# A change to a kernel

A Trainium2 kernel in raw Bass. Each change is traced through the code before it is run; then its result is given, and at the end why.

## The inputs

From the reference program:

~~~python
D_MODEL = 1024
BATCH = 1
SEQ = 256
DEPTH = 2
N_META = 16
DN_HEADS = 4
DN_DK = 128
DN_DV = 128
DN_KEY = DN_HEADS * DN_DK
DN_VAL = DN_HEADS * DN_DV
CONV_W = 4
CHUNK = 64
SA_HEADS = 8
SA_DH = 64
SA_W = SA_HEADS * SA_DH
IDX_HEADS = 8
IDX_DH = 64
K_MAX = 256
Q_BLOCK = 128
ROPE_THETA = 10000.0
MIX_W = DN_VAL + SA_W
N_GROUPS = 4
EXP_PER_GROUP = 8
N_EXPERTS = N_GROUPS * EXP_PER_GROUP
TOP_K_IN_GROUP = 2
D_EXPERT = 256
DEEPNORM_ALPHA = (2.0 * DEPTH) ** 0.25
DEEPNORM_BETA = (8.0 * DEPTH) ** -0.25
SPLIT_SIZES = (DN_KEY, DN_KEY, DN_VAL, DN_VAL, DN_HEADS, DN_HEADS,
               SA_W, SA_W, SA_W, IDX_HEADS * IDX_DH, IDX_DH, IDX_HEADS)
SPLIT_POINTS = tuple(int(s) for s in np.cumsum(SPLIT_SIZES)[:-1])
D_IN_PROJ = int(sum(SPLIT_SIZES))
VALUE_COLS = (2, 8)
F32 = jnp.float32
MEM_LEN = 256
NSA_HEADS = 8
NSA_GROUPS = 2
NSA_HEAD_DIM = 64
CMP_BLOCK = 32
CMP_STRIDE = 16
CMP_HIDDEN = 4 * NSA_HEAD_DIM
SEL_BLOCK = 64
N_SEL = 16
WINDOW = 512
GLA_HEADS = 4
def setup_inputs(seed=0):
    out = dict(first_inputs(seed))
    for name, value in second_inputs(seed + 1).items():
        if name != "x":
            out[name + "_2"] = value
    return out
def setup_inputs(seed=0):
    import zlib
    import numpy as np
    out = dict(_drawn_inputs(seed))
    spreads = {}
    factors = {'dn_norm_g': 5.228,
     'b_grp': 5.007,
     'b_rtr': 4.242,
     'ln_mix_2': 5.64,
     'b_merge_2': 8.0,
     'nsa_q_norm_2': 8.0,
     'nsa_k_norm_2': 8.0,
     'cmp_pe_2': 29.596,
     'gla_b_gate_2': 8.0,
     'gla_norm_2': 8.0,
     'mem_norm_2': 8.0,
     'mem_q_norm_2': 8.0,
     'mem_k_norm_2': 8.0,
     'ln_mlp_2': 3.414}
    for name, (base, spread) in spreads.items():
        noise = np.random.default_rng([zlib.crc32(name.encode()), seed]).standard_normal(out[name].shape)
        drawn = base * np.exp(spread * noise) if base else spread * noise
        out[name] = jnp.asarray(drawn.astype(out[name].dtype))
    for name, factor in factors.items():
        out[name] = (out[name] * factor).astype(out[name].dtype)
    return out
~~~

## The kernel

This version passes the check below. Parts that the changes do not touch are left out, as marked.

~~~python
from contextlib import ExitStack
import numpy as np
import concourse.bass as bass
from concourse import mybir
F32 = mybir.dt.float32
I32 = mybir.dt.int32
ALU = mybir.AluOpType
ACT = mybir.ActivationFunctionType
AX = mybir.AxisListType
P = 128
D = 1024
KT = D // P
# ... lines 13 to 15 left out
T = SEQ + N_META
TILES = [(0, 16), (16, 128), (144, 128)]
# ... lines 18 to 30 left out
class WeightRing:
# ... lines 32 to 37 left out
    def add(self, name, slot, dmas=1):
        before = self.last_in_slot[slot]
        self.in_slot[slot] += 16 * dmas
        self.chunks[name] = (slot, self.in_slot[slot], None if before is None else before + 1)
        self.last_in_slot[slot] = self.n
        self.n += 1
    def arrived(self, name):
        slot, value, _ = self.chunks[name]
        return self.loaded[slot], value
    def freed(self, name):
        before = self.chunks[name][2]
        return None if before is None else (self.used, before)
def constants():
    i = np.arange(P)
    c = {}
    c["ident"] = np.eye(P)
# ... lines 54 to 61 left out
    c["causal"] = np.stack([(t[None, :] <= (t0 + i)[:, None]) for t0, _ in TILES], 1)
# ... lines 63 to 74 left out
class Constants:
# ... lines 76 to 78 left out
    def load(self, names, done):
        for name in names:
            a = self.arrays[name]
            src = self.nc.inline_tensor(a, name="c_" + name + self.tag).ap()
            full = tuple(slice(None) for _ in a.shape)
            self.nc.sync.dma_start(self.buffers[name][full], src[full]).then_inc(done, 16)
    def others(self, names):
        return [name for name in self.arrays if name not in names]
def spare_products(nc, bank, stationary, moving, n):
    for _ in range(n):
        nc.tensor.matmul(bank[:, 0:512], stationary, moving, start=True, stop=True)
AHEAD = 3
def load_ahead(nc, m, A, l, chunks=range(AHEAD)):
    w_in = A["w_in"].rearrange("l (k p) n -> l p k n", p=P)
    for c in chunks:
# ... lines 94 to 121 stand in the diff
        who = taker[plan[n][0]]
        return (S["proj_by_act"] if who == "act" else S["proj_by_dve"]), sum(taker[p[0]] == who for p in plan[:n + 1])
    def on_sync(sp):
        pr = m.prm
        src = [(0, 48, A["conv_w"].rearrange("l j (t f) -> l (j t) f", f=P)[l]),
# ... lines 127 to 131 left out
        for r0, n, ap in src:
            sp.dma_start(pr[r0:r0 + n, :], ap).then_inc(S["params_loaded"], 16)
        bc = m.rows
        sp.dma_start(bc[:, 0:4], A["a_log"].rearrange("l (a n) -> l a n", a=1)[l].to_broadcast([P, 4])).then_inc(S["rows_loaded"], 16)
        sp.dma_start(bc[:, 4:8], A["dt_bias"].rearrange("l (a n) -> l a n", a=1)[l].to_broadcast([P, 4])).then_inc(S["rows_loaded"], 16)
        sp.dma_start(bc[:, 8:12], A["b_grp"].rearrange("l (a n) -> l a n", a=1)[l].to_broadcast([P, 4])).then_inc(S["rows_loaded"], 16)
        sp.dma_start(bc[:, 12:44], A["b_rtr"].rearrange("l (a n) -> l a n", a=1)[l].to_broadcast([P, 32])).then_inc(S["rows_loaded"], 16)
        for name, c0, n in (("w_grp", 0, 4), ("w_rtr", 4, 32)):
            sp.dma_start(m.w_route[:, :, c0:c0 + n],
                         A[name].rearrange("l (k p) n -> l p k n", p=P)[l]).then_inc(S["rows_loaded"], 16)
        def load(name):
            free = ring.freed(name)
            if free:
                sp.wait_ge(*free)
            slot = ring.chunks[name][0]
            done = ring.loaded[slot]
            w = W[:, slot, :].rearrange("p (k n) -> p k n", k=KT)
            if name[:3] == "out":
# ... lines 150 to 159 stand in the diff
                sp.dma_start(w[:, :, :], w_in[l, :, :, c0:c0 + 512]).then_inc(done, 16)
        def swap(r):
            x, landed = turned[r]
            w = x.shape[1]
            sp.wait_ge(S["rope_in"], landed)
            if r:
# ... lines 166 to 172 stand in the diff
        load("in5")
        swap(0)
        swap(1)
        load("in6")
        swap(2)
# ... lines 178 to 181 left out
    def on_tensor(pe):
        last_chunk = None
        for n, (kind, chunk, c0, idx) in enumerate(plan):
            if n == 2:
                pe.wait_ge(S["params_loaded"], 16 * 6)
                nc.tensor.transpose(ps[7][:, 0:81], m.prm[0:81, :], m.ident[0:81, 0:81]).then_inc(S["params_turned"], 1)
            yield projection_time(n)
            slot = ring.chunks[chunk][0]
            w = W[:, slot, :].rearrange("p (k n) -> p k n", k=KT)
            if chunk != last_chunk:
                if int(chunk[2:]) < AHEAD:
                    pe.wait_ge(m.ahead[int(chunk[2:])], l * 16 + 16)
                else:
                    pe.wait_ge(*ring.arrived(chunk))
            last_chunk = chunk
# ... lines 197 to 214 stand in the diff
        def silu(i):
            act.wait_ge(S["conv"], i + 1)
            nc.scalar.activation(m.qkvT[:, i, :], m.conv_out[:, i % 2, :], ACT.Silu).then_inc(S["conv_silu"], 1)
        for n, (kind, chunk, c0, idx) in enumerate(plan):
            if kind != "bai":
                yield projection_time(n) + 3.9
                act.wait_ge(S["proj"], n + 1)
                src = ps[n % 2]
                if kind == "conv":
                    if idx >= 3:
                        act.wait_ge(S["conv"], idx - 2)
                    nc.scalar.activation(m.xpad[:, idx % 3, 3:3 + T], src[:, 0:T], ACT.Copy).then_inc(S["proj_by_act"], 1)
# ... lines 227 to 235 stand in the diff
            if len(convs) > 1 or (convs and kind != "conv"):
                yield projection_time(n) + 4.0
                silu(convs.pop(0))
        assert not convs
    def on_vector(dve):
        yield 0
        dve.wait_ge(S["params_turned"], 1)
        nc.vector.tensor_copy(m.prmT[:, 0:81], ps[7][:, 0:81])
        dve.drain().then_inc(S["params_copied"], 1)
        for n, (kind, chunk, c0, idx) in enumerate(plan):
            if kind == "conv":
                yield projection_time(n) + 4.2
                dve.wait_ge(S["proj_by_act"], idx + 1)
                if idx >= 2:
                    dve.wait_ge(S["conv_silu"], idx - 1)
                y = m.conv_out[:, idx % 2, :]
                for j in range(4):
                    x = m.xpad[:, idx % 3, j:j + T]
                    wj = m.prmT[:, 12 * j + idx:12 * j + idx + 1]
                    if j == 0:
                        i = nc.vector.tensor_scalar(y, x, wj, None, ALU.mult)
                    else:
                        i = nc.vector.scalar_tensor_tensor(y, x, wj, y, ALU.mult, ALU.add)
                    if j < 3:
                        dve.drain()
                i.then_inc(S["conv"], 1)
# ... lines 262 to 275 stand in the diff
            nc.gpsimd.tensor_tensor(x, x, swapped, ALU.add)
            pool.drain().then_inc(S["rope_out"], 1)
    return on_sync, on_tensor, on_scalar, on_vector, on_gpsimd
DELTA_START = (66.5, 75.0, 104.0)
DELTA_STEPS = ((0.0, 4.0, 8.0, 12.0, 16.0, 4.0), (0.0, 4.0, 9.0, 14.0, 19.0, 9.0), (0.0, 4.0, 9.0, 14.0, 19.0, 9.0))
def delta_rule(nc, m, S, ctx):
    ps = m.ps
# ... lines 283 to 310 left out
    def steps(nt):
        return nt.bit_length() - 2
# ... lines 313 to 316 left out
    def end_time(c, k):
        return level_time(c, steps(TILES[c][1]) + 1) + k
    def earlier(c, extra):
        return sum(steps(TILES[b][1]) + extra for b in range(c % 2, c, 2))
    DONE = end_time(2, 12.0)
# ... lines 322 to 325 left out
    def on_tensor(pe):
        for j in range(8):
            yield norm_time(j)
            pe.wait_ge(S["d_squares"], j + 1)
            if j == 5:
                pe.wait_ge(S["params_copied"], 1)
# ... lines 332 to 334 left out
        streams = [chunk_on_tensor(pe, c, t0, n) for c, (t0, n) in enumerate(TILES)]
# ... lines 336 to 341 left out
    def chunk_on_tensor(pe, c, t0, n):
# ... lines 343 to 400 left out
        yield end_time(c, 3)
# ... lines 402 to 407 left out
        yield end_time(c, 6)
# ... lines 409 to 415 left out
    def on_scalar(act):
        for j in range(8):
            yield 4.0 * j + 9.0
            act.wait_ge(S["conv_silu"], j + 1)
# ... lines 420 to 422 left out
        nc.scalar.activation(gt[:, 0, :, :], m.bai[:, :, 0:4], ACT.Exp, scale=-1.0)
        nc.scalar.activation(gt[:, 1, 0, :], m.rows[:, 0:4], ACT.Exp)
# ... lines 425 to 434 left out
        yield from together([chunk_on_scalar(act, c, t0, n) for c, (t0, n) in enumerate(TILES)])
# ... lines 436 to 443 left out
    def chunk_on_scalar(act, c, t0, n):
# ... lines 445 to 455 left out
        nc.scalar.activation(b.AT[0:n, :, 0:n], b4(b.hi, n, n), ACT.Copy)
        q = earlier(c, 0)
        for v in range(1, steps(n) + 1):
            yield level_time(c, v + 0.25)
            act.wait_ge(S[f"d_LX{s}"], q + v)
            nc.scalar.activation(b.Pm[0:n, :, 0:n], b4(b.lo, n, n), ACT.Copy)
            act.drain().then_inc(S[f"d_P{s}"], 1)
        yield end_time(c, 1.5)
        act.wait_ge(S[f"d_wu{s}"], i)
        nc.scalar.activation(b.wT[:, :, 0:n], b4(b.lo, P, n), ACT.Copy)
# ... lines 466 to 472 stand in the diff
        yield end_time(c, 8)
        act.wait_ge(S[f"d_oS{s}"], i)
        nc.scalar.activation(oT[:, :, t0:t0 + n], b4(b.lo, P, n), ACT.Copy)
        act.drain().then_inc(S["d_oT"], 1)
    def on_vector(dve):
        yield 54.6
        dve.wait_ge(S["rows_loaded"], 16 * 6)
        a = m.bai[:, :, 4:8]
        nc.vector.tensor_tensor(gt[:, 2, :, :], a, m.rows[:, 4:8].unsqueeze(1).to_broadcast([P, 3, H]), ALU.add)
        nc.vector.memset(St[:, :, :], 0.0)
        nc.vector.tensor_scalar(m.bai[:, :, 0:4], m.bai[:, :, 0:4], -80.0, None, ALU.max)
# ... lines 484 to 502 left out
        yield from together([chunk_on_vector(dve, c, t0, n) for c, (t0, n) in enumerate(TILES)])
        yield DONE
        dve.wait_ge(S["d_z"], 1)
        nc.vector.tensor_scalar(m.zT[:, :, :], m.zT[:, :, :], m.prmT[:, 48:49], None, ALU.mult)
# ... lines 507 to 511 left out
        nc.vector.tensor_tensor(m.mixT[:, 0:4, :], oT[:, :, :], m.zT[:, :, :], ALU.mult)
# ... lines 513 to 587 left out
def sparse_attention(nc, m, S, ctx):
    ps = m.ps
# ... lines 590 to 607 left out
    assert TILES[0] == (0, M) and M <= TOP_K
# ... lines 609 to 618 left out
    def on_tensor(pe):
        for c in (1, 2):
            t0, n = TILES[c]
            ns = t0 + n
            for h in range(0, NH, 2):
                q = (c - 1) * NH + h
                yield RANK_START[c] + 1.2 * h
                if q == 0:
                    pe.wait_ge(S["rope_out"], 2)
# ... lines 628 to 630 left out
                for x in range(2):
                    nc.tensor.matmul(ps[6 + x][0:n, 0:ns], m.iqT[half(x), h // 2, t0:t0 + n], m.ikT[half(x), 0:ns],
                                     start=True, stop=True).then_inc(S["s_idx"], 1)
        for c in (1, 2):
            t0, n = TILES[c]
# ... lines 636 to 638 left out
            for h in range(0, NH, 2):
                q = a * NH + h
                yield at + pace(a) * h
                if q == 0:
                    pe.wait_ge(S["rope_out"], 4)
                    pe.wait_ge(S["s_rel"], 2 * NH)
                elif h == 0:
# ... lines 646 to 652 left out
            if a == 0:
# ... lines 654 to 656 left out
                    mm = nc.tensor.matmul(ps[6 + h % 2][0:M, h // 2 * M:h // 2 * M + M], m.sqT[half(h), h // 2, 0:M], m.skT[half(h), h // 2, 0:M], start=True, stop=True)
                mm.then_inc(S["s_short_logit"], 1)
                yield at + 17
                pe.wait_ge(S["s_short_prob"], 1)
                for h in range(NH):
# ... lines 662 to 668 stand in the diff
                mm.then_inc(S["s_short_pv"], 1)
            def turn(p):
                for x in range(2):
                    if p == 0 and x == 0:
                        pe.wait_ge(S["s_prob"], a + 1)
# ... lines 674 to 680 stand in the diff
                        mm = nc.tensor.transpose(turn_bank(a, x)[0:w, col:col + n], lg[0:n, 2 * p + x, s0:s0 + w], m.ident[0:n, 0:n])
                    if a or x:
# ... lines 683 to 689 stand in the diff
                    w = TILES[j][1]
                    for x in range(2):
                        h = 2 * p + x
                        mm = nc.tensor.matmul(ps[7][half(x), p * P:p * P + n], m.sv[0:w, j, h * 64:(h + 1) * 64],
                                              pT[0:w, x + 2 * (p % 2), j, 0:n], start=(j == 0), stop=(j == c))
# ... lines 695 to 703 left out
    def on_scalar(act):
        for c in (1, 2):
            t0, n = TILES[c]
# ... lines 707 to 714 left out
        for c in (1, 2):
            t0, n = TILES[c]
# ... lines 717 to 719 left out
            if a == 0:
                for h in range(NH):
                    yield at + pace(a) * h + 0.3
                    act.wait_ge(S["s_logit"], h + 1)
                    i = nc.scalar.activation(lg[0:n, h, 0:ns], ps[6 + h % 2][0:n, 0:ns], ACT.Copy, scale=0.125)
# ... lines 725 to 737 left out
            for h in range(NH):
                yield at + 18 + 0.5 * h
                nc.scalar.activation(lg[0:n, h, 0:ns], lg[0:n, h, 0:ns], ACT.Copy, scale=den[0:n, h:h + 1])
                if a == 0 and h == 1:
                    act.wait_ge(S["s_short_pT"], 1)
                    nc.scalar.activation(short[:, 1, :, :], ps[6][0:M, 0:NH * M].rearrange("s (h t) -> s h t", h=NH), ACT.Copy).then_inc(S["s_short_pT_sb"], 1)
                if a == 0 and h == 6:
                    act.wait_ge(S["s_short_pv"], 1)
                    nc.scalar.activation(m.mixT[:, 4:8, 0:M], ps[7][:, 0:4 * M].rearrange("p (h t) -> p h t", h=4), ACT.Copy).then_inc(S["s_short_out"], 1)
            act.drain().then_inc(S["s_prob"], 1)
            for p in range(NH // 2):
# ... lines 749 to 751 left out
                if a == 0:
                    act.wait_ge(S["s_pT"], turned(a, p))
                    nc.scalar.activation(pT[:, 2 * (p % 2):2 * (p % 2) + 2, 0:2, 0:n], ps[6][:, :].rearrange("p (j x t) -> p x j t", x=2, j=2)[:, :, :, 0:n],
                                         ACT.Copy).then_inc(S["s_pT_sb"], 1)
                else:
                    for x in range(2):
                        act.wait_ge(S["s_pT"], turned(a, p) - 1 + x)
                        nc.scalar.activation(pT[:, x + 2 * (p % 2), :, 0:n], turn_bank(a, x)[:, 0:3 * P].rearrange("p (j t) -> p j t", j=3)[:, :, 0:n],
                                             ACT.Copy).then_inc(S["s_pT_sb"], 1)
            yield at + 42
            act.wait_ge(S["s_pv"], 4 * a + 4)
            nc.scalar.activation(m.mixT[:, 4:8, t0:t0 + n], ps[7][:, :].rearrange("p (h t) -> p h t", h=4)[:, :, 0:n], ACT.Copy).then_inc(S["s_out"], 1)
# ... lines 764 to 854 left out
    while any(o is not None for o in order):
# ... lines 856 to 879 left out
def layer_norm_steps(nc, m, signals, banks, g0, b0):
    ready, centred_ready, mean, squares, var, rstd, scaled, done = signals
# ... lines 882 to 885 left out
        mm = nc.tensor.matmul(mean_bank[:, 0:T], m.mean_w[:, :], m.hT[:, k, :], start=(k == 0), stop=(k == KT - 1))
# ... lines 887 to 893 left out
    def on_scalar(act):
# ... lines 895 to 901 left out
        for k in range(KT):
            act.wait_ge(scaled, k + 1)
            nc.scalar.activation(m.hT[:, k, :], centred[:, k, :], ACT.Identity, bias=m.prmT[:, b0 + k:b0 + k + 1]).then_inc(done, 1)
    def on_vector(dve):
        dve.wait_ge(mean, 1)
        for k in range(KT):
            nc.vector.tensor_tensor(centred[:, k, :], m.hT[:, k, :], mean_bank[:, 0:T], ALU.subtract).then_inc(centred_ready, 1)
# ... lines 909 to 917 left out
def mix_and_route(nc, m, l, A, S):
    W, ring, ps = m.W, m.ring, m.ps
    with ExitStack() as ctx:
# ... lines 921 to 942 left out
        with nc.Block() as block:
            @block.sync
            def _(sp):
# ... lines 946 to 955 left out
                for c, slot in ((0, 2), (1, 0)):
                    assert ring.chunks[f"out{c}"][0] == slot
                    sp.wait_ge(ring.used, ring.last_in_slot[slot] + 1)
# ... lines 959 to 964 left out
            def _(pe):
# ... lines 966 to 986 left out
                def rows(q):
# ... lines 988 to 1027 left out
            def _(act):
                on_act(act)
                def copy_rows(q):
                    nt = TILES[q // 2][1]
                    act.wait_ge(S["r_rows"], q + 1)
                    rows = m.rowsH[0:nt, q // 2, :].rearrange("t (k p) -> t p k", k=KT)[:, 64 * (q % 2):64 * (q % 2) + 64, :]
                    nc.scalar.activation(rows, ps[q % 2][0:nt, :].rearrange("t (p k) -> t p k", k=KT), ACT.Copy).then_inc(S["r_rows_sb"], 1)
# ... lines 1035 to 1042 left out
            def _(dve):
                for n in range(KT):
                    dve.wait_ge(S["o_mm"], n + 1)
                    nc.vector.scalar_tensor_tensor(m.hT[:, n, :], m.hT[:, n, :], ALPHA, ps[n % 4][:, 0:T], ALU.mult, ALU.add).then_inc(S["o_added"], 1)
# ... lines 1047 to 1076 left out
                for s in range(2):
                    x = x8[:, :, 8 * s:8 * s + 8]
                    best, first, top = x8[:, :, 16:24], x8[:, :, 24 + 8 * s:32 + 8 * s], col[:, :, 2 + s:3 + s]
# ... lines 1080 to 1153 left out
def gather(nc, m, S, pe, count, halfway=None):
# ... lines 1155 to 1157 left out
        for c, (t0, nt) in enumerate(TILES):
# ... lines 1159 to 1164 left out
def experts(nc, m, l, A, S):
    ring, ps = m.ring, m.ps
    NB_ROW = MAX_GROUPS * BLOCKS_GROUP
    G = BLOCKS_GROUP
    with ExitStack() as ctx:
# ... lines 1170 to 1176 left out
        slot = sb("e_slot", [P, 1])
# ... lines 1178 to 1193 left out
        with nc.Block() as block:
# ... lines 1195 to 1340 left out
            def _(dve):
# ... lines 1342 to 1349 left out
                def gates_back():
                    for v in range(2):
                        nc.vector.scalar_tensor_tensor(back[:, 1 + v, :], m.token_row[:, v, :], slot[:, 0:1], m.token_row[:, 2 + v, :], ALU.is_equal, ALU.mult)
                    dve.drain()
                    nc.vector.tensor_tensor(back[:, 0, :], back[:, 1, :], back[:, 2, :], ALU.add)
                    nc.vector.tensor_scalar(slot[:, :], slot[:, :], float(P), None, ALU.add)
# ... lines 1356 to 1387 left out
                for c, (t0, nt) in enumerate(TILES):
                    nc.vector.tensor_tensor(spread[0:nt, c, :, :], m.ones[0:nt, :].unsqueeze(1).to_broadcast([nt, 4, P]),
                                            m.val[0:nt, c, :].unsqueeze(2).to_broadcast([nt, 4, P]), ALU.mult)
# ... lines 1391 to 1393 left out
                nc.vector.tensor_scalar(m.yT[:, :, :], m.hT[:, :, :], ALPHA, None, ALU.mult)
                nc.vector.tensor_scalar(slot[:, :], m.slot_id[:, :], -float(P), None, ALU.add)
# ... lines 1396 to 1416 left out
                add_parts(n + 1)
                gates_back()
                dve.drain().then_inc(S["e_back"], 1)
                for d in range(KT):
                    dve.wait_ge(S["e_part"], (n + 2) * KT + (d + 1))
# ... lines 1422 to 1428 stand in the diff
s_short_logit s_short_in s_short_exp s_short_prob s_short_pT s_short_pT_sb s_short_pv s_short_out
s_idx s_rel s_acc s_logit s_logit_sb s_max s_exp s_den s_prob s_pT s_pT_sb s_pv s_out
o_mm o_added n1_centred n1_mean n1_squares n1_var n1_rstd n1_scaled n1_done r_logitT r_logitT_sb r_logit r_exp_in r_exp r_masks r_rows r_rows_sb r_counts r_ranks r_nb r_starts r_ended r_spread r_token_row r_table
e_w1_ahead e_w1_free e_w3_free e_down_free e_w1_in e_w3_in e_down_in
e_sel e_gather0 e_gather1 e_hs0 e_hs1 e_w1_done e_w3_done e_sil e_hid e_turn e_hidT e_down e_y e_y_free e_back e_part n2_ready n2_centred n2_mean n2_squares n2_var n2_rstd n2_scaled n2_done""".split()
MIXING1 = SEMS1[:SEMS1.index("o_mm")]
EXPERTS1 = ["r_spread", "r_token_row"] + SEMS1[SEMS1.index("e_w1_ahead"):]
ROUTING1 = [name for name in SEMS1 if name not in MIXING1 and name not in EXPERTS1]
def clear(nc, signals):
    engines = (nc.sync, nc.vector, nc.scalar, nc.tensor, nc.gpsimd)
    for i, s in enumerate(signals):
        engines[i % len(engines)].sem_clear(s)
    nc.all_engine_barrier()
def first_block(nc, ps, xT, A, x, meta):
    with ExitStack() as ctx:
# ... lines 1444 to 1450 left out
        m.ps, m.xT = ps, xT
        constant = Constants(nc, ctx, C)
        K = constant.buffers
        m.ident, m.ones, m.mean_w, m.cum = K["ident"], K["ones"], K["mean_w"], K["cum"]
        m.incl, m.level0, m.levelsT = K["incl"], K["level0"], K["levelsT"]
        m.causal, m.cos, m.sin = K["causal"], K["cos"], K["sin"]
        m.rank4, m.rank8, m.before, m.count, m.slot_id = K["rank4"], K["rank8"], K["before"], K["count"], K["slot_id"]
# ... lines 1458 to 1460 left out
        m.rows = sb("rows", [P, 44])
        m.eps5 = sb("eps5", [P, 1])
        m.eps6 = sb("eps6", [P, 1])
        m.hT = sb("hT", [P, KT, T])
# ... lines 1465 to 1469 left out
        with nc.sbuf_tensor("x_tok", [P, 3, D], F32) as xt, nc.Block() as block:
            @block.sync
            def _(sp):
# ... lines 1473 to 1475 left out
                constant.load(["ident"], start)
                load_ahead(nc, m, A, 0, (0,))
                constant.load(constant.others(["ident"]), constants_in)
# ... lines 1479 to 1481 left out
            def _(pe):
                pe.wait_ge(start, 64)
                for k in range(KT):
                    if k >= 4:
                        pe.wait_ge(copied, k - 3)
                    for c, (t0, n) in enumerate(TILES):
                        mm = nc.tensor.transpose(m.ps[k % 4][:, t0:t0 + n], xt[0:n, c, k * P:(k + 1) * P], m.ident[0:n, 0:n])
                    mm.then_inc(turned, 1)
            @block.vector
            def _(dve):
                nc.vector.memset(m.eps5[:, :], 1e-5)
                nc.vector.memset(m.eps6[:, :], 1e-6)
                for k in range(KT):
                    dve.wait_ge(turned, k + 1)
# ... lines 1496 to 1502 stand in the diff
            with nc.sbuf_tensor("mixT", [P, 8, T], F32) as m.mixT:
                with ExitStack() as lay:
                    def lsb(name, shape):
                        return lay.enter_context(nc.sbuf_tensor(name, shape, F32))
                    m.qkvT = lsb("qkvT", [P, 12, T])
                    m.zT = lsb("zT", [P, 4, T])
                    m.bai = lsb("bai", [P, 3, 16])
                    m.sqT = lsb("sqT", [P, 4, T])
                    m.skT = lsb("skT", [P, 4, T])
# ... lines 1512 to 1517 stand in the diff
                    with nc.sbuf_tensor("conv_out", [P, 2, T], F32) as m.conv_out:
                        nc.vector.memset(m.xpad[:, :, 0:3], 0.0)
                        nc.vector.memset(m.bai[:, :, :], 0.0)
                        nc.vector.drain()
                        mixers(nc, m, l, A, S)
                with ExitStack() as lay:
                    def lsb(name, shape):
                        return lay.enter_context(nc.sbuf_tensor(name, shape, F32))
                    m.yT = lsb("yT", [P, KT, T])
                    m.rowsH = lsb("rowsH", [P, 3, D])
                    m.slot_of = lsb("slot_of", [P, 3, 2])
                    m.token_row = lsb("token_row", [P, 4, T])
                    m.pick = lsb("r_pick", [P, 3, 2, 32])
                    m.val = lsb("r_val", [P, 3, 4])
                    m.slot0 = lsb("r_slot0", [P, 32])
                    m.shift = lsb("r_shift", [P, 32])
                    m.Wd = lsb("e_Wd", [P, BLOCKS_GROUP, 2 * D])
                    m.w1_ahead = lsb("e_w1_ahead", [P, BLOCKS_GROUP, KT * DE])
                    m.sel = lsb("e_sel", [P, 3, P])
# ... lines 1537 to 1539 left out
        nc.vector.tensor_copy(m.xT[:, :, :], m.hT[:, :, N_META:T])
# ... lines 1541 to 1543 left out
NAMES1 = "w_in conv_w a_log dt_bias dn_norm_g w_out ln1_g ln1_b w_grp b_grp w_rtr b_rtr w1 w3 w2 ln2_g ln2_b".split()
S2 = SEQ
N_CMP = (SEQ - 32) // 16 + 1
HIDDEN = 4 * D
IN2 = dict(q=0, kc=512, vc=640, ks=768, vs=896, kw=1024, vw=1152, g=1280, gq=1304, gk=1560, gv=1816, gr=2328,
           glow=2840, mq=2856, merge=3368)
def constants2():
    i = np.arange(P)
    c = {"ident": np.eye(P), "mean_w": np.full((P, P), 1.0 / D), "mean128": np.full((P, P), 1.0 / P)}
# ... lines 1553 to 1582 left out
class Loads:
    def __init__(self, ring, items):
        self.ring, self.items, self.at = ring, items, 0
    def upto(self, sp, name):
        while True:
            n, dmas = self.items[self.at]
# ... lines 1589 to 1591 left out
            slot = self.ring.chunks[n][0]
            for dst, src in dmas:
                sp.dma_start(dst, src).then_inc(self.ring.loaded[slot], 16)
# ... lines 1595 to 1599 left out
def weights2(nc, m, l, A, ring):
    W = m.W
    w_in = A["w_in_2"].rearrange("l (k p) n -> l p k n", p=P)
# ... lines 1603 to 1612 left out
    for at, name in enumerate(CHUNKS2):
# ... lines 1614 to 1616 left out
        if name == "q":
            wq = W[:, s % 4, :].rearrange("p (k t a d) -> p k t a d", k=KT, t=4, a=2)
            dmas = [(wq[:, :, t, a, :], q_of[:, :, t, a, :]) for t in range(4) for a in range(2)]
        elif name == "nkw":
            dmas = [(view(KT)[:, :, 0:280], w_in[l, :, :, 1024:1304]), (view(KT)[:, :, 280:296], w_in[l, :, :, IN2["glow"]:IN2["glow"] + 16])]
        elif name in columns:
            dmas = [(view(KT), w_in[l, :, :, columns[name]:columns[name] + 512])]
        elif name == "br0":
            w = view(4)
            dmas = [(w[0:64, :, :], br0[l, 0, 0, :, :, :]), (w[64:128, :, :], br0[l, 0, 1, :, :, :])]
        else:
            kind, x = name[:-1], int(name[-1])
            if kind == "kv":
                dmas = []
            elif kind == "cmp":
                dmas = [(view(16), cmp1[l, x, :, :, :])]
            elif kind == "br":
                dmas = [(view(4), br[l, x, :, :, :])]
            elif kind == "wo":
                dmas = [(view(KT), w_out[l, :, :, 512 * x:512 * x + 512])]
            elif kind == "mu":
                dmas = [(view(KT), w_up[l, :, :, 512 * x:512 * x + 512])]
            else:
                dmas = [(view(4), w_down[l, x, :, :, :])]
# ... lines 1641 to 1668 left out
        def add(key, us, by):
            self.n[key] = len(self.t)
            self.t.append((self.t[-1][1] if self.t else 0.0,) * 2)
            self.t[-1] = (self.t[-1][0], self.t[-1][0] + us)
            made[by] += 1
            self.by.append(by)
            self.count.append(made[by])
# ... lines 1676 to 1718 left out
GATED_FIRST, GATED_UNIT = 45.0, 26.0
# ... lines 1720 to 1722 left out
def products(nc, m, l, A, S, loads):
    ring, ps, W, F = m.ring, m.ps, m.W, m.products
# ... lines 1725 to 1731 left out
    def bank(key):
        return ps[MOST[F.n[key] % 2]]
    def done(key):
# ... lines 1735 to 1746 left out
    def on_tensor(pe):
        def weights(chunk, k=KT):
            if chunk in ("kv0", "kv1"):
                pe.wait_ge(m.kv_ahead[int(chunk[2:])], l * 16 + 16)
            else:
                pe.wait_ge(*ring.arrived(chunk))
# ... lines 1753 to 1755 left out
        nc.tensor.transpose(ps[7][:, 0:87], m.prm[0:87, :], m.ident[0:87, 0:87]).then_inc(S["params_turned"], 1)
# ... lines 1757 to 1798 left out
        for chunk in ("gqk", "q"):
# ... lines 1800 to 1824 left out
        for chunk in ("gr", "mq"):
# ... lines 1826 to 1867 left out
    def on_scalar(act):
        yield 0
        for k in range(KT):
            nc.scalar.activation(m.hT[:, k, :], m.xT[:, k, :], ACT.Square).then_inc(S["p_sq"], 1)
# ... lines 1872 to 1876 left out
        def copy(key, dst, rows=P, cols=S2):
            act.wait_ge(S["f_mm"], done(key))
            nc.scalar.activation(dst, bank(key)[0:rows, 0:cols], ACT.Copy).then_inc(S["f_act"], 1)
# ... lines 1880 to 1913 left out
        def gate(b, n, dst):
            act.wait_ge(S["f_mm"], done(("gate", b, n)))
            nc.scalar.activation(dst, bank(("gate", b, n))[:, 0:S2], ACT.Tanh, bias=m.half[:, KT * b + n:KT * b + n + 1], scale=0.5).then_inc(S["f_act"], 1)
# ... lines 1917 to 1928 left out
    def on_vector(dve):
        yield 0
        dve.wait_ge(S["params_turned"], 1)
# ... lines 1932 to 1937 left out
        for k in range(KT):
            nc.vector.scalar_tensor_tensor(m.hT[:, k, :], m.xT[:, k, :], m.prmT[:, k:k + 1], m.rstd[:, :], ALU.mult, ALU.mult).then_inc(S["p_done"], 1)
        for x in range(2):
            yield F.end(("cmp", x))
            dve.wait_ge(S["f_mm"], done(("cmp", x)))
            nc.vector.tensor_copy(m.hid[:, x, :], bank(("cmp", x))[0:2 * N_CMP, 0:256]).then_inc(S["f_dve"], 1)
        def term(b, n, gate, out):
            dve.wait_ge(S["f_mm"], done(("branch", b, n)))
# ... lines 1946 to 1958 left out
        for n in range(KT):
            yield F.end(("wo", n))
            dve.wait_ge(S["f_mm"], done(("wo", n)))
            nc.vector.scalar_tensor_tensor(m.xT[:, n, :], bank(("wo", n))[:, 0:S2], 0.5, m.xT[:, n, :], ALU.mult, ALU.add).then_inc(S["f_dve"], 1)
# ... lines 1963 to 2005 left out
def heads2(nc, m, S, room):
    ps, F = m.ps, m.products
# ... lines 2008 to 2088 left out
    def on_vector(dve):
        for x in range(2):
            yield F.end("vc") + 4 + 1.5 * x
            dve.wait_ge(S["h_kk"], 64)
            for g in range(2):
                base = m.kk[:, x, g, 0:S2]
                src = bass.AP(base.tensor, base.offset, [list(base.ap[0]), [2, 16], [16, N_CMP]])
# ... lines 2096 to 2142 left out
def native_sparse(nc, m, S, ctx, room):
    ps, F = m.ps, m.products
# ... lines 2145 to 2214 left out
    def on_scalar(act):
# ... lines 2216 to 2219 left out
        for u, (c, x) in enumerate(UNITS):
# ... lines 2221 to 2239 left out
            nc.scalar.activation(m.o_nsa[:, 2 * x:2 * x + 2, c * P:(c + 1) * P], out_bank[:, 0:S2].rearrange("p (r q) -> p r q", r=2), ACT.Copy).then_inc(S["n_out"], 1)
# ... lines 2241 to 2292 left out
def memory2(nc, m, S, ctx, room):
    ps, F = m.ps, m.products
# ... lines 2295 to 2347 left out
    def on_scalar(act):
# ... lines 2349 to 2371 left out
        for c in range(2):
# ... lines 2373 to 2381 left out
            nc.scalar.activation(m.o_mem[:, :, c * P:(c + 1) * P], B[0][:, :].rearrange("p (h q) -> p h q", h=4), ACT.Copy).then_inc(S["m_out"], 1)
# ... lines 2383 to 2413 left out
def gated_linear(nc, m, S, room):
    ps, F = m.ps, m.products
# ... lines 2416 to 2425 left out
    first = GATED_FIRST
# ... lines 2427 to 2489 left out
    def on_scalar(act):
# ... lines 2491 to 2510 left out
        for h in range(4):
            yield END + 2 + 2 * h
            act.wait_ge(S["g_o"], h + 1)
            nc.scalar.activation(oT[:, h, :], B[h % 2][:, 0:S2], ACT.Copy).then_inc(S["g_o_sb"], 1)
# ... lines 2515 to 2597 left out
        m.products = Products()
# ... lines 2599 to 2639 left out
def mlp2(nc, m, l, A, S):
    ring, ps, W = m.ring, m.ps, m.W
# ... lines 2642 to 2648 left out
    with ExitStack() as ctx:
# ... lines 2650 to 2654 left out
        with nc.Block() as block:
# ... lines 2656 to 2730 left out
            def _(dve):
                for k in range(KT):
                    nc.vector.tensor_scalar(m.hT[:, k, :], m.xT[:, k, :], m.prmT[:, 40 + k:41 + k], None, ALU.mult).then_inc(S["u_done"], 1)
# ... lines 2734 to 2744 left out
                def add(count):
                    for n in range(KT):
                        dve.wait_ge(S["u_y"], count + (n + 1))
                        nc.vector.tensor_tensor(m.xT[:, n, :], m.xT[:, n, :], ps[4 + n % 2][:, 0:S2], ALU.add).then_inc(S["u_y_free"], 1)
# ... lines 2749 to 2765 left out
def second_block(nc, ps, xT, A, out):
    with ExitStack() as ctx:
# ... lines 2768 to 2773 left out
        m.ps, m.xT = ps, xT
        constant = Constants(nc, ctx, C, "2")
        K = constant.buffers
        m.ident, m.mean_w, m.mean128, m.mean64 = K["ident"], K["mean_w"], K["mean128"], K["mean64"]
# ... lines 2778 to 2792 left out
        m.hT = sb("hT2", [P, KT, S2])
# ... lines 2794 to 2798 left out
        with nc.sbuf_tensor("mem_tok", [P, 2, D], F32) as mt, nc.Block() as block:
# ... lines 2800 to 2823 left out
            def _(act):
                for k in range(KT):
                    act.wait_ge(mem_copied, k + 1)
                    nc.scalar.activation(m.hT[:, k, :], m.memT[:, k, :], ACT.Square).then_inc(mem_sq, 1)
# ... lines 2828 to 2842 left out
        S = signals
# ... lines 2844 to 2880 left out
        ps = [ctx.enter_context(nc.psum_tensor(f"bank{i}", [P, 512], F32)) for i in range(8)]
# ... lines 2882 to 2898 left out
~~~

## The check

Each version is built for the chip and then run in the instruction-level simulator with its race detector on. The run must end, and the outputs must be finite and agree with the reference within bounds. A version can fail by a data race, a semaphore race, a deadlock, NaN or inf, wrong values, a read of memory that it has not written, or a refusal by the build. The simulator fills memory that was never written with NaN and refuses most reads of bytes that still belong to an earlier tile.

## Change 1, to the kernel above

~~~diff
--- before.py
+++ after.py
@@ -94,28 +94,28 @@
         w = m.W[:, c, :].rearrange("p (k n) -> p k n", k=KT)
         nc.sync.dma_start(w, w_in[l, :, :, 512 * c:512 * c + 512]).then_inc(m.ahead[c], 16)
 def projection_time(n):
-    if n < 12:
+    if n < 14:
         return 4.0 * n
-    if n < 15:
-        return 48.0 + 2.0 * (n - 12)
-    if n < 28:
-        return 54.0 + 4.0 * (n - 15)
-    if n < 31:
-        return 111.0 + 9.5 * (n - 28)
-    return 150.0 + 8.0 * (n - 31)
+    if n < 27:
+        return 56.0 + 4.0 * (n - 14)
+    if n < 34:
+        return (111.0, 115.0, 119.0, 123.0, 127.0, 129.0, 131.0)[n - 27]
+    return 150.0 + 8.0 * (n - 34)
 def projections(nc, m, l, A, S):
     w_in = A["w_in"].rearrange("l (k p) n -> l p k n", p=P)
     w_out = A["w_out"].rearrange("l (k p) n -> l p k n", p=P)
     W, ring, ps = m.W, m.ring, m.ps
     plan = [("conv", f"in{c}", 128 * j, 4 * c + j) for c in range(3) for j in range(4)]
-    plan += [("bai", "in8", 0, j) for j in range(3)]
-    plan += [("rope", "in8", 16, 0)]
-    plan += [("rope", "in7", 128 * j, 1 + j) for j in range(4)]
+    plan += [("rope", "in8", 0, 0)]
+    plan += [("rope", "in7", 0, 1), ("bai", "in8", 0, 0)]
+    plan += [("rope", "in7", 128 * j, 1 + j) for j in range(1, 4)]
     plan += [("rope", "in4", 128 * j, 5 + j) for j in range(4)]
     plan += [("rope", "in5", 128 * j, 9 + j) for j in range(4)]
+    plan += [("value", "in6", 128 * j, j) for j in range(4)]
     plan += [("sv", "in6", 0, j) for j in range(3)]
     plan += [("z", "in3", 128 * j, j) for j in range(4)]
-    taker = {"conv": "act", "z": "act", "rope": "act", "sv": "act", "bai": "dve"}
+    taker = {"conv": "act", "z": "act", "rope": "act", "value": "act", "sv": "act", "bai": "dve"}
+    products = [n for n, p in enumerate(plan) if p[0] not in ("bai", "sv")]
     rope_dst = [m.ikT[:, :]] + [x[:, j, :] for x in (m.iqT, m.sqT, m.skT) for j in range(4)]
     turned = [(m.ikT[:, :].unsqueeze(1), 1), (m.iqT[:, :, :], 5), (m.sqT[:, :, :], 9), (m.skT[:, :, :], 13)]
     def taken(n):
@@ -150,10 +150,8 @@
                 c = int(name[3:])
                 sp.dma_start(w, w_out[l, :, :, 512 * c:512 * c + 512]).then_inc(done, 16)
             elif name == "in8":
-                sp.dma_start(w[:, :, 0:8], w_in[l, :, :, 2048:2056]).then_inc(done, 16)
-                sp.dma_start(w[:, :, 8:16], w_in[l, :, :, 4168:4176]).then_inc(done, 16)
-                sp.dma_start(w[:, :, 16:80], w_in[l, :, :, 4104:4168]).then_inc(done, 16)
-                sp.dma_start(w[:, :, 80:144], w_in[l, :, :, 4104:4168]).then_inc(done, 16)
+                sp.dma_start(w[:, :, 0:72], w_in[l, :, :, 4104:4176]).then_inc(done, 16)
+                sp.dma_start(w[:, :, 72:80], w_in[l, :, :, 2048:2056]).then_inc(done, 16)
             else:
                 c = int(name[2:])
                 c0 = 512 * c + (8 if c >= 4 else 0)
@@ -166,7 +164,10 @@
                 sp.wait_ge(S["rope_out"], r)
             for h in (0, 64):
                 for a in (0, 32):
-                    sp.dma_start(m.rope_tmp[h + a:h + a + 32, 0:w, :], x[h + 32 - a:h + 64 - a, :, :]).then_inc(S["rope_swapped"], 16)
+                    first = 0 if r == 0 else h
+                    sp.dma_start(m.rope_tmp[h + a:h + a + 32, 0:w, :], x[first + 32 - a:first + 64 - a, :, :]).then_inc(S["rope_swapped"], 16)
+            if r == 0:
+                sp.dma_start(x[64:128, :, :], x[0:64, :, :]).then_inc(S["rope_swapped"], 16)
         load("in8")
         load("in7")
         load("in4")
@@ -197,18 +198,21 @@
             if n >= 2:
                 pe.wait_ge(*taken(n - 2))
             bank = ps[n % 2]
-            for k in range(KT):
-                st = dict(start=(k == 0), stop=(k == KT - 1))
-                if kind == "sv":
-                    t0, nt = TILES[idx]
-                    mm = nc.tensor.matmul(bank[0:nt, 0:512], m.hT[:, k, t0:t0 + nt], w[:, k, :], **st)
-                elif kind == "bai":
-                    t0, nt = TILES[idx]
-                    mm = nc.tensor.matmul(bank[0:nt, 0:16], m.hT[:, k, t0:t0 + nt], w[:, k, 0:16], **st)
-                else:
-                    mm = nc.tensor.matmul(bank[:, 0:T], w[:, k, c0:c0 + P], m.hT[:, k, :], **st)
+            if kind == "bai":
+                pe.wait_ge(S["bai_sb"], 1)
+                for c, (t0, nt) in enumerate(TILES):
+                    mm = nc.tensor.transpose(bank[0:nt, 16 * c:16 * c + 16], m.baiT[64:80, t0:t0 + nt], m.ident[64:80, 64:80])
+            elif kind == "sv":
+                t0, nt = TILES[idx]
+                for j in range(4):
+                    pe.wait_ge(S["value_sb"], j + 1)
+                    mm = nc.tensor.transpose(bank[0:nt, j * P:(j + 1) * P], m.svT[:, j, t0:t0 + nt], m.ident[:, :])
+            else:
+                rows = 80 if chunk == "in8" else P
+                for k in range(KT):
+                    mm = nc.tensor.matmul(bank[0:rows, 0:T], w[:, k, c0:c0 + rows], m.hT[:, k, :], start=(k == 0), stop=(k == KT - 1))
             mm.then_inc(S["proj"], 1)
-            if n + 1 == len(plan) or plan[n + 1][1] != chunk:
+            if n in products and (n == products[-1] or plan[products[products.index(n) + 1]][1] != chunk):
                 nc.tensor.drain().then_inc(ring.used, 1)
     def on_scalar(act):
         convs = []
@@ -227,9 +231,16 @@
                     convs.append(idx)
                 elif kind == "z":
                     nc.scalar.activation(m.zT[:, idx, :], src[:, 0:T], ACT.Copy).then_inc(S["proj_by_act"], 1)
+                elif chunk == "in8":
+                    nc.scalar.activation(m.baiT[64:80, :], src[64:80, 0:T], ACT.Copy).then_inc(S["bai_sb"], 1)
+                    nc.scalar.activation(m.ikT[0:64, :], src[0:64, 0:T], ACT.Copy).then_inc(S["proj_by_act"], 1)
+                    act.drain().then_inc(S["rope_in"], 1)
                 elif kind == "rope":
                     nc.scalar.activation(rope_dst[idx], src[:, 0:T], ACT.Copy).then_inc(S["proj_by_act"], 1)
                     act.drain().then_inc(S["rope_in"], 1)
+                elif kind == "value":
+                    nc.scalar.activation(m.svT[:, idx, :], src[:, 0:T], ACT.Copy).then_inc(S["proj_by_act"], 1)
+                    act.drain().then_inc(S["value_sb"], 1)
                 else:
                     nt = TILES[idx][1]
                     nc.scalar.activation(m.sv[0:nt, idx, :], src[0:nt, 0:512], ACT.Copy).then_inc(S["proj_by_act"], 1)
@@ -262,14 +273,16 @@
             elif kind == "bai":
                 yield projection_time(n) + 2.0
                 dve.wait_ge(S["proj"], n + 1)
-                nt = TILES[idx][1]
-                nc.vector.tensor_copy(m.bai[0:nt, idx, :], ps[n % 2][0:nt, 0:16])
+                for c, (t0, nt) in enumerate(TILES):
+                    turned_bai = ps[n % 2][0:nt, 16 * c:16 * c + 16]
+                    nc.vector.tensor_copy(m.bai[0:nt, c, 0:8], turned_bai[:, 8:16])
+                    nc.vector.tensor_copy(m.bai[0:nt, c, 8:16], turned_bai[:, 0:8])
                 dve.drain().then_inc(S["proj_by_dve"], 1)
     def on_gpsimd(pool):
         for r, (x, _) in enumerate(turned):
             w = x.shape[1]
             swapped = m.rope_tmp[:, 0:w, :]
-            pool.wait_ge(S["rope_swapped"], 64 * (r + 1))
+            pool.wait_ge(S["rope_swapped"], 64 * (r + 1) + 16)
             nc.gpsimd.tensor_tensor(swapped, swapped, m.sin[:, :].unsqueeze(1).to_broadcast([P, w, T]), ALU.mult)
             nc.gpsimd.tensor_tensor(x, x, m.cos[:, :].unsqueeze(1).to_broadcast([P, w, T]), ALU.mult)
             pool.drain()
@@ -466,7 +479,7 @@
         nc.scalar.activation(b.u[0:n, :, :], b4(b.hi, n), ACT.Copy)
         act.drain().then_inc(S[f"d_wu_sb{s}"], 1)
         if c == 2:
-            yield max(end_time(c, 4), projection_time(34) + 4)
+            yield max(end_time(c, 4), projection_time(37) + 4)
             act.drain()
             nc.scalar.activation(m.zT[:, :, :], m.zT[:, :, :], ACT.Silu)
             act.drain().then_inc(S["d_z"], 1)
@@ -662,7 +675,7 @@
                     mm = nc.tensor.transpose(ps[6][0:M, M * h:M * h + M], short[:, 0, h, :], m.ident[0:M, 0:M])
                 mm.then_inc(S["s_short_pT"], 1)
                 yield at + 19
-                pe.wait_ge(S["proj_by_act"], 12 + 13 + 1)
+                pe.wait_ge(S["proj_by_act"], 12 + 13 + 4 + 1)
                 pe.wait_ge(S["s_short_pT_sb"], 1)
                 for h in range(NH):
                     mm = nc.tensor.matmul(ps[7][half(h), h // 2 * M:h // 2 * M + M], m.sv[0:M, 0, h * 64:(h + 1) * 64], short[:, 1, h, :], start=True, stop=True)
@@ -674,7 +687,7 @@
                     if p and (a or x == 0):
                         pe.wait_ge(S["s_pT_sb"], turned(a, p - 1) - (1 - x) * a)
                     if a and p == 0 and x:
-                        pe.wait_ge(S["proj_by_act"], 12 + 13 + 3 + 4)
+                        pe.wait_ge(S["proj_by_act"], 12 + 13 + 4 + 3 + 4)
                     for j in range(c + 1):
                         s0, w = TILES[j]
                         col = (j if a else 2 * j + x) * P
@@ -683,7 +696,7 @@
                         mm.then_inc(S["s_pT"], 1)
             def values(p):
                 if a == 0 and p == 0:
-                    pe.wait_ge(S["proj_by_act"], 12 + 13 + 3)
+                    pe.wait_ge(S["proj_by_act"], 12 + 13 + 4 + 3)
                     pe.wait_ge(S["s_short_out"], 1)
                 pe.wait_ge(S["s_pT_sb"], turned(a, p))
                 for j in range(c + 1):
@@ -1422,7 +1435,7 @@
                     nc.vector.tensor_tensor(m.hT[:, d, :], m.yT[:, d, :], ps[6 + d % 2][:, 0:T], ALU.add).then_inc(S["e_y_free"], 1)
                     dve.drain().then_inc(S["n2_ready"], 1)
                 on_dve(dve)
-SEMS1 = """params_loaded params_turned params_copied rows_loaded proj proj_by_act proj_by_dve rope_in rope_swapped rope_out conv conv_silu
+SEMS1 = """params_loaded params_turned params_copied rows_loaded proj proj_by_act proj_by_dve bai_sb value_sb rope_in rope_swapped rope_out conv conv_silu
 d_squares d_norms d_ln d_rnorm d_normed d_gin d_gexp d_oT d_state d_z d_osq d_onorm d_ornorm
 d_gcum0 d_gc0 d_dif0 d_decay0 d_kv0 d_kv_sb0 d_kk0 d_LA0 d_LAT0 d_X0 d_Y0 d_LX0 d_P0 d_PY0 d_YP0 d_wu0 d_wu_sb0 d_wS0 d_vnew0 d_oS0
 d_gcum1 d_gc1 d_dif1 d_decay1 d_kv1 d_kv_sb1 d_kk1 d_LA1 d_LAT1 d_X1 d_Y1 d_LX1 d_P1 d_PY1 d_YP1 d_wu1 d_wu_sb1 d_wS1 d_vnew1 d_oS1
@@ -1496,7 +1509,7 @@
                     nc.vector.tensor_copy(m.hT[:, k, :], m.ps[k % 4][:, 0:T]).then_inc(copied, 1)
         ring = m.ring = WeightRing([sem(f"loaded{i}") for i in range(SLOTS)], sem("used"))
         for name, slot in CHUNK_SLOTS:
-            ring.add(name, slot, dmas=4 if name == "in8" else int(name not in ("in0", "in1", "in2")))
+            ring.add(name, slot, dmas=2 if name == "in8" else int(name not in ("in0", "in1", "in2")))
         signals = {name: sem(name) for name in SEMS1}
         S = signals
         with nc.Fori(0, DEPTH) as l:
@@ -1512,6 +1525,8 @@
                     m.iqT = lsb("iqT", [P, 4, T])
                     m.ikT = lsb("ikT", [P, T])
                     m.sv = lsb("sv", [P, 3, 512])
+                    m.svT = m.zT
+                    m.baiT = lsb("baiT", [P, T])
                     room = m.xT[:, :, :].rearrange("p k t -> p (k t)")
                     m.rope_tmp = room[:, 0:4 * T].rearrange("p (j t) -> p j t", j=4)
                     m.xpad = room[:, 4 * T:4 * T + 3 * (3 + T)].rearrange("p (j t) -> p j t", j=3)
~~~

### Trace

1. The diff in order.
 - `projection_time`: new breakpoints for 37 products instead of 35.
 - `plan`: one `bai` entry instead of three, placed after the first `in7` rope. Four `value` entries are added, and `products` is new.
 - `in8` load: two DMAs, columns 0:72 and 72:80.
 - `swap`: round 0 reads partitions 0:64 only and adds a DMA duplicating `ikT` into 64:128.
 - PE: `bai` and `sv` become transposes from `baiT` and `svT`. The `ring.used` rule changes.
 - ACT: copies into `baiT`, `ikT[0:64]` and `svT`, with `bai_sb` and `value_sb`.
 - DVE: `bai` gets six small copies and one `proj_by_dve`.
 - Pool: wait becomes `64 * (r + 1) + 16`.
 - Constants: `projection_time(37)`, and `proj_by_act` counts raised by 4.
 - `dmas=2` for `in8`; `svT` aliases `zT`; `baiT` is new.

2. The plan by index: conv 0–11, `in8` rope 12, `in7` rope 13, bai 14, ropes 15–17, 18–21 and 22–25, value 26–29, sv 30–32, z 33–36. Times: n=11 gives 44, n=12 gives 48, n=13 gives 52, n=14 gives 56, n=26 gives 104, n=30 gives 123, n=33 gives 131, n=36 gives 166. `projection_time(37)` is 174, the same value the old `projection_time(34)` gave, and it falls after the last z copy at 169.9.

3. Is the weight ring still released once per chunk? `products` omits 14 and 30–32. At n=12 the next product is 13 with another chunk, so `used` rises. At 13 the next product is 15, still `in7`, so there is no increment. At 29 the next is 33 in `in3`, so there is one. The chunk order stays in0, in1, in2, in8, in7, in4, in5, in6, in3, one increment each. The extra `arrived("in8")` at n=14 asks for a value already reached, so it cannot block.

4. Do the columns match? `in8` columns 0:64 hold 4104:4168, 64:72 hold 4168:4176, and 72:80 hold 2048:2056. The transpose puts the last two groups at 0:8 and 8:16, and DVE writes `bai[0:8]` from 8:16 and `bai[8:16]` from 0:8, the old layout. Operands `baiT[64:80]` and `ident[64:80, 64:80]` both start at partition 64. The three outputs occupy columns 0:48 of bank `ps[0]`, inside 2 KiB. PE waits for `taken(12)` and `bai_sb`, so `ps[0]` is read out and `baiT` is written first.

5. Does the rope swap count hold? Round 0 issues four DMAs plus the duplicate, 80; Pool waits for 80. Round 1 waits for 144, round 3 for 320, and the total is 4·64+16 = 320. Sync waits for `rope_out` before later rounds, so no round's increments fill another's wait. The duplicate writes `ikT[64:128]`, while `rope_tmp` reads only 0:64, so no two of these DMAs conflict. Pool touches `ikT` only after all five.

6. Can `svT = zT` collide? Values land in `zT` at 26–29, and transposes 30–32 wait for `value_sb`, which is at 4 by then. The first z copy waits for `proj` ≥ 34, from a PE product after those transposes; the TensorE page of the Trainium skill states that matmuls start and end in program order. The overwrite therefore follows the reads.

7. The `proj_by_act` totals: 12 conv + 13 rope + 4 value = 29, first sv 30, all sv 32, all z 36. The three edited waits agree. Whether PE reaches `at + 19` for a=0 after time 123 depends on `at`, set in left-out lines; nothing printed decides it.

8. Who reads `m.bai`, and when? In `delta_rule`, DVE does `yield 54.6`, waits only for `rows_loaded`, then takes `a = m.bai[:, :, 4:8]` into `gt[:, 2]` and clamps `m.bai[:, :, 0:4]`. No wait names the bai copy; both are DVE work, so order on that queue is what connects them. Before the change the copies were yielded at 48+2, 50+2 and 52+2 = 54.0, just ahead of 54.6. Now the only bai step has `yield projection_time(n) + 2.0` with n=14, that is 56+2 = 58.0. Is 54.6 moved anywhere in the diff? It is not.

9. The streams' yielded values are issue times for one engine. The projection DVE stream ends its convs at 44+4.2 = 48.2 and next offers 58.0, while the delta stream offers 54.6. The delta stream goes first by time. The merging code is left out, but yields serve no other purpose in the printed lines. `m.bai` was set by `nc.vector.memset(m.bai[:, :, :], 0.0)`, so the early read gets finite zeros, not NaN.

10. What follows: `gt[:, 2]` becomes `dt_bias` alone, and ACT's `Exp` on `m.bai[:, :, 0:4]` sees zeros, giving beta 1/2 for every token. Decay and beta lose all dependence on the input, in every head and both layers, and the real copy at 58 comes too late. Can the late copy also race with ACT's read of `m.bai[:, :, 0:4]`? DVE's copy waits only for `proj` ≥ 15, which depends on ACT copies around 51.9. Ordering would need DVE to wait for ACT's exponentials before 58; those lines (484 to 502) are left out. A race is possible; the stale gates occur either way.

11. Weighing: steps 3 to 7 close except for the unseen `at`. The gate read at 54.6 ahead of its producer at 58.0 is fixed by queue order on every schedule and gives finite, wrong gates. A race report on the late write is the alternative, if no unseen wait orders it. The forecast is wrong values in the output.

Verdict before the run: it gives wrong values (chance of passing: 10 in 100).

### Result

The version failed with a data race.

~~~text
RaceCondition: Single-core race (core 0)
WRITE(bai) without proper synchronization with prior op READ(bai) which is Activation instruction #35, but this WRITE is only synchronized with Activation instructions through #33.
Prior Instruction I-1317 : ACT Activation wait:S[d_gin]>=1 out=[dt.float32@d_gt_set:[[60, 128], [1, 12]]] in=[dt.float32@bai_set:[[48, 128], [16, 3], [1, 4]], 0, -1, 0] func=ActivationFunctionType.Exp 
Current Instruction I-1770 : DVE TensorCopy wait:S[proj]>=15 out=[dt.float32@bai_set:[[48, 16], [1, 8]]] in=[dt.float32@bank0_set+8:[[512, 16], [1, 8]]] 
~~~

## Trying a fix

Steps 8 to 10 found it, and step 10 named this race: DVE's copy I-1770, waiting only for `proj` ≥ 15, follows ACT's `Exp` I-1317, which `d_gin` released. The 58.0 slot must precede 54.6; subtracting two from `projection_time(14)` restores 54.0.

~~~diff
--- before.py
+++ after.py
@@ -272,5 +272,5 @@
                 i.then_inc(S["conv"], 1)
             elif kind == "bai":
-                yield projection_time(n) + 2.0
+                yield projection_time(n) - 2.0
                 dve.wait_ge(S["proj"], n + 1)
                 for c, (t0, nt) in enumerate(TILES):
~~~

At 54.0 the copies precede the delta stream's first DVE work at 54.6, so `d_gin` and ACT's `Exp` follow complete gates. DVE now waits early for `proj` ≥ 15; product 14 needs `taken(12)` and `bai_sb`, both from ACT's slot at 51.9, so no printed cycle arises. Left-out PE work before 56 that needs later DVE work could deadlock, and the unseen `at` of step 7 could too. Passing is likely. Chance of passing: 83 in 100.

The patched version passed the check.

The patched version passed, which confirms that the bai copies belong ahead of the delta rule's gate work on DVE; it was not run on a chip. The code that merges the streams is left out; that moving this one `yield` alone removes the race bears out step 9's reading of it. The patch cures the fault: the gates are built from the copied values, and the single transposed bai product stays. DVE may wait earlier for product 14. `yield 54.6` is still a bare number, so a later move of the plan could break the order again.

## Why change 1 failed

A write must be ordered after an earlier read of the same bytes; the race message states the rule. Before the change, the copies were offered at 50, 52 and 54.0, all before 54.6, so queue order on DVE, with the `dve.drain()` after each copy, protected the clamp and the gate sum, and ACT's read came behind them through `S["d_gin"]`, which DVE likely raises after the clamp. A chip would get wrong gates (not run): the Trainium skill says the VectorE queue is strict FIFO, so `gt[:, 2]` would be built from the memset's zeros.

The trace in hindsight. Steps 8 and 9 hold and decide the case. Step 11 went wrong in ranking: step 10 rightly left the race to waits not seen, but step 11 put wrong values first. The printed lines pointed to a race without proving it: the copy's step begins with only `dve.wait_ge(S["proj"], n + 1)`, and PE's part waits on `bai_sb` and `taken(12)`, both raised by ACT's copies of n=12, neither by the gate `Exp`. A wait in left-out DVE lines, ahead of the copy on the same queue, could still have ordered it; the message shows that none did. A race report stops the run before outputs are compared.

Step 10 also took ACT's `Exp` to see zeros always. With the race it may see late, unclamped values; only `gt[:, 2]` is certain to come from zeros.

Step 5 miscounted: `turned` has four rounds, so 4·64+16 and the wait of round 3 are 272, not 320. The rope conclusion stands.

To carry over. When a change moves a producer in a stream that is merged by `yield` times, compare its new time with every consumer on that engine; if it slips behind, check first for a race with readers on other engines, since the detector reports that before values are compared.
